# A change to a kernel

A Trainium2 kernel in raw Bass. Each change is traced through the code before it is run; then its result is given, and at the end why.

## The inputs

From the reference program:

~~~python
D_MODEL = 1024
BATCH = 1
SEQ = 512
DEPTH = 2
D_CONV = D_MODEL
CONV_WIDTH = 3
RET_HEADS = 4
RET_QK_DIM = 128
RET_V_DIM = 256
RET_QK = RET_HEADS * RET_QK_DIM
RET_V = RET_HEADS * RET_V_DIM
CHUNK = 128
ROPE_BASE = 10000.0
D_FF = 4 * D_MODEL
EPS = 1e-6
MAX_START = 1024
IN_SIZES = (D_CONV, D_CONV, D_CONV, RET_QK, RET_QK, RET_V, RET_V, D_MODEL, D_MODEL)
D_IN = 3 * D_CONV + 2 * RET_QK + 2 * RET_V + 2 * D_MODEL
DEPTH_2 = 1
GRID_W = 64
CTX_LEN = 256
N_MIXERS = 2
N_MOD = 6
NORM_EPS = 1e-6
NA_HEADS = 16
NA_HEAD_DIM = D_MODEL // NA_HEADS
NA_WIN_H = 8
NA_WIN_W = 16
HY_FILTER_WIDTH = 64
HY_EMB_DIM = 33
HY_BANDS = (HY_EMB_DIM - 1) // 2
HY_SHORT_WIDTH = 3
HY_DECAY_TARGET = 1e-2
HY_SHORT_DECAY_PCT = 0.3
HY_LONG_DECAY_PCT = 1.5
D_FF_2 = 2816
FFN_CONV_WIDTH = 3
_drawn_inputs = setup_inputs
def setup_inputs(seed=0):
    out = dict(first_inputs(seed))
    for name, value in second_inputs(seed + 1).items():
        if name != "x":
            out[name + "_2"] = value
    return out
def setup_inputs(seed=0):
    import zlib
    import numpy as np
    out = dict(_drawn_inputs(seed))
    spreads = {}
    factors = {'ret_norm': 6.576,
     'norm_final': 2.727,
     'l0_norm1_2': 7.842,
     'l0_na_q_gain_2': 8.0,
     'l0_na_k_gain_2': 8.0,
     'l0_na_rpb_2': 8.0,
     'l0_ffn_conv_b_2': 31.567,
     'l0_norm2_2': 8.0}
    for name, (base, spread) in spreads.items():
        noise = np.random.default_rng([zlib.crc32(name.encode()), seed]).standard_normal(out[name].shape)
        drawn = base * np.exp(spread * noise) if base else spread * noise
        out[name] = __import__('jax').numpy.asarray(drawn.astype(out[name].dtype))
    for name, factor in factors.items():
        out[name] = (out[name] * factor).astype(out[name].dtype)
    return out
~~~

## The kernel

This version passes the check below. Parts that the changes do not touch are left out, as marked.

~~~python
from contextlib import ExitStack
import numpy as np
import concourse.bass as bass
from concourse import mybir
F32 = mybir.dt.float32
F32R = mybir.dt.float32r
I32 = mybir.dt.int32
ACT = mybir.ActivationFunctionType
ALU = mybir.AluOpType
AX_X = mybir.AxisListType.X
P = 128
D = 1024
DT = D // P
S = 512
# ... lines 15 to 18 left out
RH, RQK, RV = 4, 128, 256
TOK = S // P
# ... lines 21 to 54 left out
MOD_TILES = 6 * DT
MOD_LAYER = MOD_TILES // DEPTH
MOD_GROUP = MOD_LAYER // FF_GROUPS
MOD_CTX = 2 * DT * MOD_GROUP // MOD_TILES
MOD_REST = MOD_GROUP - MOD_CTX
MOD_GROUPS = MOD_TILES // MOD_GROUP
MOD_ORDER = [t for g in range(MOD_GROUPS) for t in
             [g * MOD_CTX + s for s in range(MOD_CTX)] + [2 * DT + g * MOD_REST + s for s in range(MOD_REST)]]
CTX = 256
GRID_W, GRID_H = 64, S // 64
NH, HD = 16, 64
WIN = 16
CT = CTX // P
# ... lines 68 to 93 stand in the diff
MASKED = 1e30
BIG = 3e38
FF2 = 2816
FF2_T = FF2 // P
FF2_GROUPS = [8, 8, 6]
ATT_JOB = DEPTH * LAYER_JOBS
# ... lines 100 to 114 left out
PAR_KG = PAR_QG + 1
# ... lines 116 to 118 left out
PAR_BCTX = PAR_BMOD + 2 * MOD_TILES
PAR_FREQ = PAR_BCTX + 4 * DT
PAR_COND = PAR_FREQ + 1
PARAMS = -(-(PAR_COND + 2 * DT) // 8) * 8
HALF_PI = float(np.pi / 2)
PI_LOW = 3.1415925
INV_2PI = float(1.0 / (2.0 * np.pi))
TWO_PI_1 = 6.28125
TWO_PI_2 = 1.9350051879882812e-03
TWO_PI_3 = float(2 * np.pi - 6.28125 - 1.9350051879882812e-03)
ROUND_MAGIC = 12582912.0
def build(nc, x, ctx_in, weights, mod_weights, params, positions, decay, key_mask, rpb, block_ones, ident, out):
# ... lines 131 to 133 left out
    with ctx:
        sem = lambda name: ctx.enter_context(nc.semaphore(name))
        KB = 1024
        base = -(-nc.sbuf_base // 64) * 64
        def at(name, offset, shape, dt=F32):
            return nc.alloc_sbuf_tensor_at(name, [P, *shape], dt, offset=base + offset)
# ... lines 140 to 142 left out
        X = at("X", 0, [DT, S])
# ... lines 144 to 152 left out
        par = at("par", 204 * KB, [PARAMS])
        ones = at("ones", 204 * KB + 4 * PARAMS, [P])
        mod = at("mod", 204 * KB + 4 * PARAMS + 512, [2 * MOD_TILES])
        cond = at("cond", 204 * KB + 4 * PARAMS + 512 + 8 * MOD_TILES, [DT, 2])
        eps = at("eps", 204 * KB + 4 * PARAMS + 512 + 8 * MOD_TILES + 64, [1])
        small = at("small", 204 * KB + 4 * PARAMS + 512 + 8 * MOD_TILES + 96, [8])
        mod_ctx = at("mod_ctx", 204 * KB + 4 * PARAMS + 512 + 8 * MOD_TILES + 320, [4 * DT])
        E = at("E", 104 * KB, [4, S])
        ROOT, SUMSQ = 2, 3
# ... lines 162 to 165 left out
        V_hi = at("V_hi", 80 * KB, [TOK, RH * RV], F32R)
        V_lo = at("V_lo", 96 * KB, [TOK, RH * RV], F32R)
        z_pos = at("z_pos", 124 * KB, [S], I32)
        z = at("z", 48 * KB, [2, S + 4])
        HC_hi = at("HC_hi", 80 * KB, [DT, CTX], F32R)
        HC_lo = at("HC_lo", 88 * KB, [DT, CTX], F32R)
        HC_lo_f = at("HC_lo_f", 88 * KB, [DT, CTX])
        ctx_sb = at("ctx_sb", 96 * KB, [DT, CTX])
# ... lines 174 to 203 stand in the diff
        w_hi_ready = sem("w_hi_ready")
        w_lo_ready = sem("w_lo_ready")
        jobs_done = sem("jobs_done")
        bank_free = sem("bank_free")
        tiles_ready = sem("tiles_ready")
        v_banks = sem("v_banks")
# ... lines 210 to 239 left out
        item_ready = sem("item_ready")
        v_mm = sem("v_mm")
        v_ready = sem("v_ready")
        bias_ready = sem("bias_ready")
        s_ready = sem("s_ready")
        min_ready = sem("min_ready")
# ... lines 246 to 252 stand in the diff
        conv_ready = sem("conv_ready")
        out_stored = sem("out_stored")
        block = ctx.enter_context(nc.Block())
        @block.sync
        def _(sp):
            sp.dma_start(X[:, :, :], x).then_inc(in_loaded, 16)
# ... lines 259 to 269 left out
        def _(pool):
            def low(n, q):
                pool.wait_ge(w_hi_ready, n + 1)
                nc.gpsimd.tensor_tensor(w_lo[:, q, :], w_raw[:, q, :], w_hi[:, q, :].bitcast(F32),
                                        ALU.subtract).then_inc(w_lo_ready, 1)
            def low_rounds(first, last):
                with pool.Fori(first, last) as i:
# ... lines 277 to 280 left out
            with pool.Fori(0, QUARTERS // 2) as b:
                for half in range(2):
                    for s in range(QT_JOBS):
                        low(b * (2 * QT_JOBS) + (ATT_JOB + half * QT_JOBS + s), (half * QT_JOBS + s) % RING)
                    for hh in range(QT_HEADS):
                        head = b * (2 * QT_HEADS) + (half * QT_HEADS + hh)
                        side = hh % 2
# ... lines 288 to 295 stand in the diff
                                toeplitz[:, side, t:t + n], ALU.subtract)
                        last.then_inc(bias_ready, 1)
            low_rounds(WO_ROUND, ROUNDS)
        @block.tensor
        def _(pe):
            def product(dst, w, xs, start, stop):
                for a, (l, r) in enumerate(((0, 0), (0, 1), (1, 0))):
                    mm = nc.tensor.matmul(dst, w[l], xs[r], start=start and a == 0, stop=stop and a == 2)
                return mm
            def job(n, q, hi, lo, tiles, kt=DT):
                pe.wait_ge(w_lo_ready, n + 1)
                pe.wait_ge(bank_free, n + 1)
                for k in range(kt):
                    if tiles is not None:
                        pe.wait_ge(tiles_ready, tiles + (k + 1))
                    mm = product(ps[:, q, :], (w_hi[:, q, k * P:(k + 1) * P], w_lo[:, q, k * P:(k + 1) * P]),
                                 (hi[:, k, :], lo[:, k, :]), k == 0, k == kt - 1)
                mm.then_inc(jobs_done, 1)
            def jobs(n0, count, hi, lo, tiles, kt=DT, before=None):
                with pe.Fori(0, count // RING) as i:
                    for q in range(RING):
                        if before is not None and q == 0:
                            pe.wait_ge(*before)
                        job(n0 + i * RING + q, q, hi, lo, tiles, kt)
# ... lines 320 to 323 left out
            def value_jobs(n0, tiles):
                for i in range(V_JOBS // RING):
                    pe.wait_ge(w_lo_ready, n0 + (i + 1) * RING)
                    for t in range(TOK):
                        n = n0 + i * RING + t
                        pe.wait_ge(bank_free, n + 1)
                        for k in range(DT):
                            mm = product(
# ... lines 332 to 334 left out
                        if t < TOK - 1:
                            mm.then_inc(v_banks, 1)
                    mm.then_inc(jobs_done, RING)
            def attention(L):
                pe.wait_ge(tiles_ready, L * LAYER_TILES + TILE_OG)
                def scores(u):
                    h, j = divmod(u, TOK)
                    if u >= 2:
                        pe.wait_ge(st_ready, L * 16 + (u - 1))
                    k_tile = slice(j * P, (j + 1) * P)
                    product(ps[:, 4 + u % 2, 0:S - j * P], (A_hi[:, RH + h, k_tile], A_lo[:, RH + h, k_tile]),
                            (A_hi[:, h, j * P:S], A_lo[:, h, j * P:S]), True, True).then_inc(sc_ready, 1)
                def values(u):
                    h, j = divmod(u, TOK)
# ... lines 349 to 352 left out
                    for t in range(2):
                        v = slice((2 * h + t) * P, (2 * h + t + 1) * P)
                        mm = product(ps[:, O_BANK + t, j * P:S], (V_hi[:, j, v], V_lo[:, j, v]),
                                     (ST[:, u % 3, 0, 0:n], ST[:, u % 3, 1, 0:n]), j == 0, j == TOK - 1)
                    mm.then_inc(pv_done, 1)
# ... lines 358 to 362 left out
                units = RH * TOK
                scores(0)
                for u in range(units):
                    if u + 1 < units:
                        scores(u + 1)
                    values(u)
                    if u % TOK == 1 and u > TOK:
                        variance(u // TOK - 1)
# ... lines 371 to 375 left out
            with pe.Fori(0, DEPTH) as L:
# ... lines 377 to 398 left out
                with pe.Fori(0, FF_GROUPS // 2) as g2:
                    for half, (hi, lo) in enumerate(((A_hi, A_lo), (C_hi, C_lo))):
# ... lines 401 to 403 left out
                        jobs(ng + DT, DT, hi, lo, tiles + TILE_FF + g2 * (2 * DT) + half * DT)
# ... lines 405 to 408 left out
                        for s in range(MOD_CTX):
                            mm = nc.tensor.matmul(ps[:, MOD_BANK, bass.ds((g * MOD_CTX + s + MOD_LAYER) * 2, 2)],
                                                  ctx_acc[:, s, :], ones[:, 0:2], start=True, stop=True)
                        mm.then_inc(mod_used, 1)
# ... lines 413 to 415 left out
            nc.tensor.matmul(ps[:, MOD_BANK, 0:CTX], ones[:, :], ctx_sum[:, :], start=True,
                             stop=True).then_inc(ctx_ms_ready, 1)
            def quarter(b, half):
# ... lines 419 to 422 left out
                def head_sums(i):
                    width = CTX if i in (2, 4) else S
# ... lines 425 to 427 left out
                    nc.tensor.matmul(ps[:, 4 + i % 2, 0:width], block_sb[:, :], prob[:, i % 2, 0:width],
                                     start=True, stop=True).then_inc(hn_ready, 1)
                def ctx_keys(s, t):
                    q = slot(s)
                    pe.wait_ge(w_lo_ready, n0 + (s + 1))
                    for k in range(DT):
                        pe.wait_ge(hc_ready, k + 1)
                        mm = product(ps[:, 6 + t, 0:CTX],
                                     (w_hi[:, q, k * P:(k + 1) * P], w_lo[:, q, k * P:(k + 1) * P]),
                                     (HC_hi[:, k, :], HC_lo[:, k, :]), k == 0, k == DT - 1)
                    mm.then_inc(kc_mm, 1)
                def values():
                    pe.wait_ge(w_lo_ready, n0 + QT_JOBS)
                    pe.wait_ge(item_ready, item0 + 2)
                    q = slot(2 * QT_TILES)
                    for tile in range(7):
                        if tile == 4:
                            pe.wait_ge(hn_root, item0 + ITEMS)
                            pe.wait_ge(kc_read, (b * 2 + half) * QT_TILES + 2)
                        for k in range(DT):
                            if tile < len(V_STARTS):
                                toks = slice(V_STARTS[tile], V_STARTS[tile] + P)
                                w = (H_hi[:, k, toks], H_lo[:, k, toks])
                            else:
                                toks = slice((tile - 5) * P, (tile - 4) * P)
                                w = (HC_hi[:, k, toks], HC_lo[:, k, toks])
                            mm = product(ps[:, 4 + tile // 2, (tile % 2) * V_COLS:(tile % 2 + 1) * V_COLS], w,
                                         [x[:, q:q + 2, k * P:(k + 1) * P] for x in (w_hi, w_lo)], k == 0, k == DT - 1)
                        if tile % 2:
                            mm.then_inc(v_mm, 1)
                    mm.then_inc(jobs_done, 2)
# ... lines 459 to 472 left out
                values()
                unit0 = (b * 2 + half) * QT_UNITS
                head0 = (b * 2 + half) * QT_HEADS
                pe.wait_ge(item_ready, item0 + ITEMS)
                pe.wait_ge(v_ready, (b * 2 + half) * 4 + 4)
                def scores(u):
# ... lines 479 to 519 stand in the diff
                    quarter(b, half)
            jobs(WO_ROUND * RING, DT, A_hi, A_lo, None)
            norm_sum(2 * DEPTH + 2)
            n, tile = FF2_ROUND * RING, ATT_TILE + 2 * DT
            for g, kt in enumerate(FF2_GROUPS):
                hi, lo = ((A_hi, A_lo), (B_hi, B_lo))[g % 2]
                jobs(n, 2 * kt, H_hi, H_lo, ATT_TILE + DT)
                jobs(n + 2 * kt, DT, hi, lo, tile, kt)
# ... lines 528 to 530 left out
        def _(act):
# ... lines 532 to 534 left out
            def ahead(r, q):
# ... lines 536 to 541 left out
                nc.scalar.activation(w_hi[:, s, :], w_raw[:, s, :], ACT.Copy).then_inc(w_hi_ready, 1)
# ... lines 543 to 557 left out
            def root(v):
                act.wait_ge(ms_ready, v + 1)
                nc.scalar.activation(E[:, ROOT, :], ps[:, NORM_BANK, :], ACT.Sqrt, bias=eps[:, :],
                                     scale=1.0 / D).then_inc(rt_ready, 1)
# ... lines 562 to 565 left out
            for q in range(RING - 1):
                act.wait_ge(w_loaded[q], 16)
                nc.scalar.activation(w_hi[:, q, :], w_raw[:, q, :], ACT.Copy).then_inc(w_hi_ready, 1)
            with act.Fori(0, DEPTH) as L:
# ... lines 570 to 572 left out
                for h in range(RH):
                    act.wait_ge(pv_done, L * (RH * TOK) + TOK * (h + 1))
                    for t in range(2):
                        nc.scalar.activation(Clf[:, 2 * h + t, :], ps[:, O_BANK + t, :], ACT.Copy)
# ... lines 577 to 579 left out
                    nc.scalar.activation(Af[:, h, :], ps[:, h, :], ACT.Sqrt, bias=eps[:, :],
                                         scale=1.0 / RV).then_inc(dev_ready, 1)
# ... lines 582 to 584 left out
                def conv_in(r, i, s):
                    if s % 3 == 0:
                        evacuate(r, s % RING, ACT.Copy, Cf[:, s % RING, :])
# ... lines 588 to 602 left out
            act.dma_start(ident_sb[:, :], ident).then_inc(late_loaded, 16)
            for side in range(2):
                act.dma_start(toeplitz[:, side, :], rpb[side]).then_inc(toep_loaded[side], 16)
# ... lines 606 to 608 left out
            nc.scalar.activation(ctx_root[:, :], ps[:, MOD_BANK, 0:CTX], ACT.Sqrt, bias=eps[:, :],
                                 scale=1.0 / D).then_inc(ctx_rt_ready, 1)
            def quarter(b, half):
                r0 = b * (2 * QT_JOBS // RING) + ATT_ROUND
                item0 = b * (2 * ITEMS) + half * ITEMS
                unit0 = (b * 2 + half) * QT_UNITS
# ... lines 615 to 617 left out
                def squares(i):
                    s, is_ctx = ((0, False), (1, False), (2, True), (2, False), (3, True), (3, False))[i]
                    if is_ctx:
                        t = s - 2
                        act.wait_ge(kc_mm, (b * 2 + half) * QT_TILES + (t + 1))
                        src, width = ps[:, 6 + t, 0:CTX], CTX
                    else:
                        r, q = place(s)
                        act.wait_ge(jobs_done, r * RING + (q + 1 + RING))
                        src, width = ps[:, q, :], S
                    if i >= 2:
                        act.wait_ge(hn_ready, item0 + (i - 1))
                    nc.scalar.activation(prob[:, i % 2, 0:width], src, ACT.Square).then_inc(sq_ready, 1)
                def head_roots(i):
                    width = CTX if i in (2, 4) else S
                    act.wait_ge(hn_ready, item0 + (i + 1))
                    if i >= 2:
                        act.wait_ge(item_ready, item0 + (i - 1))
# ... lines 636 to 649 stand in the diff
                squares(1)
                head_roots(0)
                squares(2)
                head_roots(1)
                ahead(*place(2))
                squares(3)
                head_roots(2)
                squares(4)
                head_roots(3)
                squares(5)
                head_roots(4)
                head_roots(5)
# ... lines 662 to 671 stand in the diff
                        act.wait_ge(bias_ready, head + 1)
                        act.dma_start(toeplitz[:, side, :], rpb[head + 2]).then_inc(toep_loaded[side], 16)
            with act.Fori(0, QUARTERS // 2) as b:
                for half in range(2):
                    quarter(b, half)
            phase(WO_ROUND, DT // RING)
            root(2 * DEPTH + 2)
            r, m0 = FF2_ROUND, 0
            for g, kt in enumerate(FF2_GROUPS):
                def gate(r, i, s):
# ... lines 682 to 685 left out
                    nc.scalar.activation(gated[:, t, 1:S + 1], ps[:, s, :], ACT.Copy).then_inc(ev_ready, 1)
                    m = i * 2 + (m0 + t)
                    act.wait_ge(conv_ready, m + 1)
                    nc.scalar.activation(conv[:, t, :], conv[:, t, :], ACT.Gelu,
                                         bias=par[:, bass.ds(m + PAR_CB2, 1)]).then_inc(ev_ready, 1)
# ... lines 691 to 701 left out
        def _(dve):
            fence = dve.drain
            V = nc.vector
            def split(whole, hi, lo, ready=tiles_ready):
                fence()
                V.tensor_copy(hi, whole)
                fence()
                V.tensor_tensor(lo, whole, hi.bitcast(F32), ALU.subtract).then_inc(ready, 1)
# ... lines 710 to 713 left out
            def sum_squares(m, first):
                fence()
                V.tensor_tensor(E[:, 0, :], X[:, m, :], X[:, m, :], ALU.mult)
                fence()
                if first:
                    return V.tensor_copy(E[:, SUMSQ, :], E[:, 0, :])
                return V.tensor_tensor(E[:, SUMSQ, :], E[:, SUMSQ, :], E[:, 0, :], ALU.add)
            def norm(v, gain):
                dve.wait_ge(rt_ready, v + 1)
                V.reciprocal(E[:, ROOT, :], E[:, ROOT, :])
                fence()
                for m in range(DT):
                    V.scalar_tensor_tensor(out=Hlf[:, m, :], in0=X[:, m, :], scalar=gain(m),
                                           in1=E[:, ROOT, :], op0=ALU.mult, op1=ALU.mult)
                    split(Hlf[:, m, :], H_hi[:, m, :], H_lo[:, m, :])
            def add_to_stream(r, i, q, squares=False, first=False):
                job_done(r, q)
                m = i * RING + q
                add = V.tensor_tensor(X[:, m, :], X[:, m, :], ps[:, q, :], ALU.add)
                add.then_inc(bank_free, 1)
                if squares:
                    return sum_squares(m, first)
# ... lines 736 to 743 left out
            fence()
            V.tensor_scalar(Cf[:, 0, :], Cf[:, 0, :], par[:, PAR_FREQ:PAR_FREQ + 1], None, ALU.mult)
            for which, shift in ((0, 0.25), (1, 0.0)):
                fence()
                V.tensor_scalar(Cf[:, 1, :], Cf[:, 0, :], INV_2PI, shift, ALU.mult, ALU.add)
                fence()
                V.tensor_scalar(Cf[:, 1, :], Cf[:, 1, :], ROUND_MAGIC, None, ALU.add)
                fence()
                V.tensor_scalar(Cf[:, 1, :], Cf[:, 1, :], -ROUND_MAGIC, None, ALU.add)
                fence()
                V.scalar_tensor_tensor(out=Cf[:, 2, :], in0=Cf[:, 1, :], scalar=-TWO_PI_1, in1=Cf[:, 0, :],
                                       op0=ALU.mult, op1=ALU.add)
                fence()
                V.scalar_tensor_tensor(out=Cf[:, 3, :], in0=Cf[:, 1, :], scalar=-TWO_PI_2, in1=Cf[:, 2, :],
                                       op0=ALU.mult, op1=ALU.add)
                fence()
                V.scalar_tensor_tensor(out=Cf[:, 2, :], in0=Cf[:, 1, :], scalar=-TWO_PI_3, in1=Cf[:, 3, :],
                                       op0=ALU.mult, op1=ALU.add)
                fence()
                if which == 0:
                    V.tensor_scalar(Cf[:, 2, :], Cf[:, 2, :], HALF_PI, None, ALU.add)
                    fence()
# ... lines 766 to 773 left out
            with dve.Fori(0, DEPTH) as L:
# ... lines 775 to 788 left out
                for i in range(V_JOBS // RING):
                    for t in range(TOK):
                        if t < TOK - 1:
                            dve.wait_ge(v_banks, (L * (V_JOBS // RING) + i) * (TOK - 1) + (t + 1))
                        else:
                            job_done(r + (JOB_V // RING + i), t)
                        bank = ps[:, t, :].rearrange("p (h v) -> p h v", v=RV)
# ... lines 796 to 803 left out
                        cols = slice(i * 512, (i + 1) * 512)
                        split(Cf[:, 0, :], V_hi[:, t, cols], V_lo[:, t, cols])
                for u in range(RH * TOK):
                    h, j = divmod(u, TOK)
                    n = S - j * P
                    dve.wait_ge(sc_ready, L * (RH * TOK) + (u + 1))
                    if u >= 3:
                        dve.wait_ge(pv_done, L * (RH * TOK) + (u - 2))
# ... lines 812 to 834 left out
                with dve.Fori(0, DT // RING) as i:
                    for t in range(RING):
# ... lines 837 to 857 left out
                        split(Blf[:, m, :], B_hi[:, m, :], B_lo[:, m, :])
                with dve.Fori(0, PAIR_JOBS // RING) as i:
                    for q in range(0, RING, 2):
# ... lines 861 to 864 left out
                        fence()
                        V.tensor_tensor(Alf[:, m, :], Cf[:, 4, :], Alf[:, m, :], ALU.add)
                        split(Alf[:, m, :], A_hi[:, m, :], A_lo[:, m, :])
# ... lines 868 to 872 left out
                def ff_up(n_ev, hi, lo, lo_f):
                    with dve.Fori(0, DT // RING) as i:
                        for q in range(RING):
# ... lines 876 to 878 left out
                            split(lo_f[:, m, :], hi[:, m, :], lo[:, m, :])
# ... lines 880 to 889 left out
                def mod_sums(g):
                    dve.wait_ge(mod_loaded, (L * FF_GROUPS + g + 1) * 16)
                    for who, tiles, acc in ((1, MOD_CTX, ctx_acc[:, :, :]), (0, MOD_GROUP, mod_w[:, :, 0:P])):
                        V.tensor_scalar(acc, mod_w[:, 0:tiles, 0:P], cond[:, 0, who:who + 1], None, ALU.mult)
                        for k in range(1, DT):
                            fence()
                            last = V.scalar_tensor_tensor(out=acc, in0=mod_w[:, 0:tiles, k * P:(k + 1) * P],
                                                          scalar=cond[:, k, who:who + 1], in1=acc,
                                                          op0=ALU.mult, op1=ALU.add)
# ... lines 899 to 907 left out
                V.tensor_tensor(mod[:, bass.ds(lanes, 2 * MOD_LAYER)], ps[:, MOD_BANK, 0:2 * MOD_LAYER],
                                par[:, bass.ds(lanes + PAR_BMOD, 2 * MOD_LAYER)], ALU.add)
                lanes = L * (2 * DT)
                V.tensor_tensor(mod_ctx[:, bass.ds(lanes, 2 * DT)], ps[:, MOD_BANK, 2 * MOD_LAYER:2 * MOD_LAYER + 2 * DT],
                                par[:, bass.ds(lanes + PAR_BCTX, 2 * DT)], ALU.add)
            def by_column(ap):
                return ap.rearrange("p (r c) -> p c r", c=GRID_W)
            def in_columns(ap):
                return ap.rearrange("p (c r) -> p c r", r=GRID_H)
# ... lines 917 to 931 left out
            for a, (which, who, gain) in enumerate(((SC1, 0, PAR_N1), (SC1, 1, PAR_N1), (SC2, 0, PAR_N2))):
                fence()
                tiles = MOD_CTX if which < 2 else MOD_REST
                V.scalar_tensor_tensor(out=gains[:, a * DT:(a + 1) * DT].rearrange("p (g s) -> p g s", s=tiles),
                                       in0=all_of(which, who), scalar=1.0,
                                       in1=par[:, gain:gain + DT].rearrange("p (g s) -> p g s", s=tiles),
                                       op0=ALU.add, op1=ALU.mult)
            V.tensor_scalar(gains[:, 3 * DT:3 * DT + 1], par[:, PAR_QG:PAR_QG + 1], -HD ** -0.5, None, ALU.mult)
            dve.wait_ge(rt_ready, 2 * DEPTH + 1)
            V.reciprocal(E[:, ROOT, :], E[:, ROOT, :])
            fence()
# ... lines 943 to 945 left out
                last = sum_squares(m, m == 0)
            last.then_inc(ss_ready, 1)
            dve.wait_ge(late_loaded, 16 * LATE)
            V.tensor_tensor(ctx_sq[:, :, :].rearrange("p k t -> p (k t)"), ctx_sb[:, :, :].rearrange("p k t -> p (k t)"),
                            ctx_sb[:, :, :].rearrange("p k t -> p (k t)"), ALU.mult)
            fence()
# ... lines 952 to 957 stand in the diff
                dve.wait_ge(rt_ready, v + 1)
                V.reciprocal(E[:, ROOT, :], E[:, ROOT, :])
                fence()
                for m in range(DT):
                    src, rstd, dst = X[:, m, :], E[:, ROOT, :], Hlf[:, m, :]
                    if columns_order:
                        src, rstd, dst = by_column(src), by_column(rstd), in_columns(dst)
                    V.scalar_tensor_tensor(out=dst, in0=src, scalar=gains[:, gain0 + m:gain0 + m + 1], in1=rstd,
                                           op0=ALU.mult, op1=ALU.mult)
                    fence()
                    V.tensor_scalar(Hlf[:, m, :], Hlf[:, m, :], vector(shift, m), None, ALU.add)
                    split(Hlf[:, m, :], H_hi[:, m, :], H_lo[:, m, :])
            adaptive(2 * DEPTH + 1, 0, SH1, True)
            dve.wait_ge(ctx_rt_ready, 1)
            V.reciprocal(ctx_root[:, :], ctx_root[:, :])
            fence()
            for m in range(DT):
                V.scalar_tensor_tensor(out=HC_lo_f[:, m, :], in0=ctx_sb[:, m, :], scalar=gains[:, DT + m:DT + m + 1],
                                       in1=ctx_root[:, :], op0=ALU.mult, op1=ALU.mult)
                fence()
                V.tensor_scalar(HC_lo_f[:, m, :], HC_lo_f[:, m, :], vector(SH1, m, 1), None, ALU.add)
                split(HC_lo_f[:, m, :], HC_hi[:, m, :], HC_lo[:, m, :], hc_ready)
            def quarter(b, half):
                r0 = b * (2 * QT_JOBS // RING) + ATT_ROUND
                item0 = b * (2 * ITEMS) + half * ITEMS
                unit0 = (b * 2 + half) * QT_UNITS
                q_gain, k_gain = gains[:, 3 * DT:3 * DT + 1], par[:, PAR_KG:PAR_KG + 1]
# ... lines 985 to 1022 stand in the diff
                    dve.wait_ge(o_ready, (b * 2 + half) * QT_HEADS + (hh + 1))
                    V.tensor_copy(A_hi[rows, m, :], ps[rows, 2 + hh % 2, :])
                    fence()
                    V.tensor_tensor(A_lo[rows, m, :], ps[rows, 2 + hh % 2, :], A_hi[rows, m, :].bitcast(F32),
                                    ALU.subtract).then_inc(o_split, 1)
                for i in range(ITEMS):
                    item(i)
                for pair_ in range(4):
                    first, count = 2 * pair_, 2 if pair_ < 3 else 1
                    n = count * V_COLS
                    if pair_ < 3:
# ... lines 1034 to 1055 stand in the diff
                    quarter(b, half)
            for i in range(DT // RING):
                for q in range(RING):
                    m = i * RING + q
                    job_done(WO_ROUND + i, q)
                    V.scalar_tensor_tensor(out=by_column(X[:, m, :]), in0=in_columns(ps[:, q, :]), scalar=vector(G1, m),
                                           in1=by_column(X[:, m, :]), op0=ALU.mult, op1=ALU.add).then_inc(bank_free, 1)
# ... lines 1063 to 1068 left out
            for g, kt in enumerate(FF2_GROUPS):
                hi, lo, lo_f = ((A_hi, A_lo, Alf), (B_hi, B_lo, Blf))[g % 2]
                with dve.Fori(0, 2 * kt // RING) as i:
                    for t in range(2):
                        m = i * 2 + (m0 + t)
                        col = lambda tap: par[:, bass.ds(m + (PAR_CONV2 + tap * FF2_T), 1)]
                        fence()
                        dve.wait_ge(ev_ready, m * 2 + (ATT_EV + 1))
                        V.tensor_scalar(conv[:, t, :], gated[:, t, 1:S + 1], col(1), None, ALU.mult)
                        fence()
                        V.scalar_tensor_tensor(out=conv[:, t, :], in0=gated[:, t, 0:S], scalar=col(0), in1=conv[:, t, :],
                                               op0=ALU.mult, op1=ALU.add)
                        fence()
                        V.scalar_tensor_tensor(out=conv[:, t, :], in0=gated[:, t, 2:S + 2], scalar=col(2),
                                               in1=conv[:, t, :], op0=ALU.mult, op1=ALU.add).then_inc(conv_ready, 1)
# ... lines 1084 to 1087 left out
                        split(lo_f[:, k, :], hi[:, k, :], lo[:, k, :])
                r += 2 * kt // RING
                m0 += kt
                for i in range(DT // RING):
                    for q in range(RING):
                        m = i * RING + q
                        job_done(r + i, q)
                        add = V.scalar_tensor_tensor(out=X[:, m, :], in0=ps[:, q, :], scalar=vector(G2, m),
                                                     in1=X[:, m, :], op0=ALU.mult, op1=ALU.add)
                        add.then_inc(bank_free, 1)
# ... lines 1098 to 1101 left out
def columns(v):
    return np.ascontiguousarray(v.reshape(-1, P).T)
def hybrid_stream(w_in, w_conv_out, w_ret_out, w_o, w_up, w_down):
    t = tiles_of(w_in)
    conv_b, conv_c, conv_u = t[0:DT], t[DT:2 * DT], t[2 * DT:3 * DT]
    at = 3 * DT
# ... lines 1108 to 1111 left out
    both = lambda *parts: np.stack(parts, 1).reshape(-1, P, D)
# ... lines 1113 to 1116 left out
    return np.concatenate(blocks)
def decay_table():
    log_gamma = np.log1p(-np.exp2(-5.0 - np.arange(RH)))
    rel = np.arange(S)[None, :] - np.arange(P)[:, None]
    t = np.where(rel >= 0, np.exp(log_gamma[:, None, None] * np.maximum(rel, 0)), 0.0) * RQK ** -0.5
    return np.ascontiguousarray(t.transpose(1, 0, 2).astype(np.float32))
def stream_of_features(x):
    return np.ascontiguousarray(x.T.reshape(-1, P, x.shape[0]).transpose(1, 0, 2))
def attention_stream(w_qkv, w_o, w_up, w_down):
# ... lines 1126 to 1129 left out
    for i in range(QUARTERS):
        t = slice(i * QT_TILES, (i + 1) * QT_TILES)
        blocks += [q[t], k[t], v[t]]
    blocks.append(tiles_of(w_o))
    m = 0
    for kt in FF2_GROUPS:
        blocks.append(np.stack([g[m:m + kt], a[m:m + kt]], 1).reshape(-1, P, D))
        down = tiles_of(w_down[m * P:(m + kt) * P])
        blocks.append(np.pad(down, ((0, 0), (0, 0), (0, D - down.shape[2]))))
        m += kt
    return np.concatenate(blocks)
def key_masks():
# ... lines 1142 to 1150 stand in the diff
    cq, rq = np.arange(P) // GRID_H, np.arange(P) % GRID_H
    cl, rk = np.arange(REACH) // GRID_H - reach_left, np.arange(REACH) % GRID_H
    wide = np.pad(rpb, ((0, 2), (0, 0), (P // GRID_H, P // GRID_H + REACH_COLS)))
    dr = rk[None, :] - rq[:, None] + GRID_H - 1
    dc = cl[None, :] - cq[:, None] + WIN - 1 + P // GRID_H
    return np.ascontiguousarray(wide[:, dr, dc])
def parameters(a):
    layers = [np.concatenate([columns(a["norm_mix"][l]), columns(a["norm_mlp"][l]), columns(a["ret_norm"][l]),
                              columns(a["conv_w"][l].reshape(-1))], 1) for l in range(DEPTH)]
    half = RQK // 2
    freq = (np.float32(ROPE_BASE) ** (-np.arange(half, dtype=np.float32) / np.float32(half))).astype(np.float32)
    cond = np.stack([columns(a["c_2"][0]), columns(a["c_ctx_2"])], 2).reshape(P, -1)
    parts = layers + [
        columns(a["norm_final"]), columns(a["l0_norm1_2"]), columns(a["l0_norm2_2"]),
        np.tile(a["l0_na_q_gain_2"], 2)[:, None], np.tile(a["l0_na_k_gain_2"], 2)[:, None],
        columns(a["l0_ffn_conv_w_2"].reshape(-1)), columns(a["l0_ffn_conv_b_2"]),
        np.repeat(columns(a["l0_b_mod_2"])[:, MOD_ORDER], 2, axis=1),
        np.repeat(columns(a["l0_b_mod_2"])[:, :2 * DT], 2, axis=1), np.tile(freq, 2)[:, None], cond]
    p = np.concatenate(parts, 1)
    return np.pad(p, ((0, 0), (0, PARAMS - p.shape[1])))
def kernel(**inputs):
    import concourse.bacc as bacc
    from concourse.bass_utils import run_bass_kernel_spmd
    a = {k: np.asarray(v) for k, v in inputs.items()}
    blocks = [hybrid_stream(*(a[n][l] for n in ("w_in", "w_conv_out", "w_ret_out", "w_o", "w_up", "w_down")))
              for l in range(DEPTH)]
    blocks.append(attention_stream(a["l0_na_w_qkv_2"], a["l0_na_w_o_2"], a["l0_ffn_w_up_2"], a["l0_ffn_w_down_2"]))
    mod_blocks = tiles_of(a["l0_w_mod_2"])[MOD_ORDER].reshape(-1, MOD_GROUP, P, D).transpose(0, 2, 1, 3)
    head_rows = np.arange(P) // HD
    arrays = {
        "x": stream_of_features(a["x"][0]),
        "context": stream_of_features(a["ctx_2"][0]),
        "weights": np.concatenate(blocks),
        "mod_weights": np.ascontiguousarray(mod_blocks),
        "params": parameters(a),
        "positions": np.ascontiguousarray(np.broadcast_to(a["positions"], (P, S))),
# ... lines 1187 to 1189 left out
        "block_ones": (head_rows[:, None] == head_rows[None, :]).astype(np.float32),
        "identity": np.eye(P, dtype=np.float32),
    }
    nc = bacc.Bacc("TRN2", target_bir_lowering=False, num_devices=1)
    args = [nc.dram_tensor(name, v.shape, mybir.dt.from_np(v.dtype), kind="ExternalInput").ap()
            for name, v in arrays.items()]
    out = nc.dram_tensor("out", (P, DT, S), F32, kind="ExternalOutput").ap()
    build(nc, *args, out)
    got = run_bass_kernel_spmd(nc, [arrays], core_ids=[0]).results[0]["out"]
    return np.ascontiguousarray(got.transpose(2, 1, 0).reshape(1, S, D))
~~~

## The check

Each version is built for the chip and then run in the instruction-level simulator with its race detector on. The run must end, and the outputs must be finite and agree with the reference within bounds. A version can fail by a data race, a semaphore race, a deadlock, NaN or inf, wrong values, a read of memory that it has not written, or a refusal by the build. The simulator fills memory that was never written with NaN and refuses most reads of bytes that still belong to an earlier tile.

## Change 1, to the kernel above

~~~diff
--- before.py
+++ after.py
@@ -68,26 +68,24 @@
 QUARTERS = 4
 QT_TILES = DT // QUARTERS
 QT_HEADS = NH // QUARTERS
-KEY0 = [0, 64, 192, 320]
-KEYS = [192, 256, 256, 192]
+KEYS = 256
+KEY0 = [0, 64, 192, 256]
 KIND = [0, 1, 1, 2]
-KIND_KEYS = [192, 256, 192]
-MASKS = sum(KIND_KEYS)
-MASK_OFF = [0, KIND_KEYS[0], KIND_KEYS[0] + KIND_KEYS[1]]
-BIAS_OFF = [off + CTX * kind for kind, off in enumerate(MASK_OFF)]
-BIAS_LEN = MASKS + 3 * CTX
+REAL = [slice(0, 192), slice(0, KEYS), slice(64, KEYS)]
+REAL_KEYS = [s.stop - s.start for s in REAL]
+MASKS = sum(REAL_KEYS)
+MASK_OFF = [0, REAL_KEYS[0], REAL_KEYS[0] + REAL_KEYS[1]]
+UNIT_KEYS = KEYS + CTX
+BIAS_LEN = 3 * UNIT_KEYS
 REACH_COLS = 32
 REACH = REACH_COLS * GRID_H
-TOEPLITZ_OFF = [REACH - KIND_KEYS[0], 0, 0]
+TOEPLITZ_OFF = [REACH - 192, 0, 0]
 V_STARTS = [0, 64, 192, 320, 384]
 VA, VB, VC, VD, VE, VX0, VX1 = range(7)
 V_COLS = QT_TILES * P
-CHUNKS = [
-    [(0, VA, slice(0, 64)), (64, VB, slice(0, P))],
-    [(0, VB, slice(0, P)), (128, VC, slice(0, P))],
-    [(0, VC, slice(0, P)), (128, VD, slice(0, P))],
-    [(0, VD, slice(0, P)), (64, VE, slice(64, P))],
-]
+CHUNK_COLS = [[KEYS, KEYS + P, 64, 0], [KEYS, KEYS + P, 0, 128], [KEYS, KEYS + P, 128, 0], [KEYS, KEYS + P, 64, 128]]
+SHARED_V = [VB, VD]
+OWN_V = [[(VA, slice(0, 64)), (VC, slice(0, P))], [(VC, slice(0, P)), (VE, slice(64, P))]]
 QT_JOBS = 3 * QT_TILES
 QT_UNITS = QT_HEADS * TOK
 ITEMS = 3 * QT_TILES
@@ -174,30 +172,27 @@
         q_hi = at("q_hi", 96 * KB, [QT_TILES, S], F32R)
         q_lo = at("q_lo", 100 * KB, [QT_TILES, S], F32R)
         q_lo_f = at("q_lo_f", 100 * KB, [QT_TILES, S])
-        k_hi = at("k_hi", 104 * KB, [QT_TILES, S], F32R)
-        k_lo = at("k_lo", 108 * KB, [QT_TILES, S], F32R)
-        k_lo_f = at("k_lo_f", 108 * KB, [QT_TILES, S])
-        kc_hi = at("kc_hi", 112 * KB, [QT_TILES, CTX], F32R)
-        kc_lo = at("kc_lo", 114 * KB, [QT_TILES, CTX], F32R)
-        kc_lo_f = at("kc_lo_f", 114 * KB, [QT_TILES, CTX])
-        v_hi = at("v_hi", 116 * KB, [7, V_COLS], F32R)
-        v_lo = at("v_lo", 123 * KB, [7, V_COLS], F32R)
-        prob = at("prob", 130 * KB, [2, S])
-        pt_hi = at("pt_hi", 134 * KB, [S], F32R)
-        pt_lo = at("pt_lo", 136 * KB, [S], F32R)
-        head_root = at("head_root", 134 * KB, [2, S])
+        k_hi = at("k_hi", 104 * KB, [QT_TILES * (S + CTX) + S - CTX], F32R)
+        k_lo = at("k_lo", 110 * KB, [QT_TILES * (S + CTX) + S - CTX], F32R)
+        k_lo_f = at("k_lo_f", 110 * KB, [QT_TILES * (S + CTX) + S - CTX])
+        v_sb = at("v_sb", 116 * KB, [7, V_COLS])
+        prob = at("prob", 123 * KB, [3, S])
+        pt = at("pt", 129 * KB, [2, 4, 2, P])
+        head_root = at("head_root", 129 * KB, [2, S])
         toeplitz = at("toeplitz", 138 * KB, [2, REACH])
         mask_sb = at("mask_sb", 140 * KB, [MASKS])
         block_sb = at("block_sb", 140 * KB + 4 * MASKS, [P])
         ident_sb = at("ident_sb", 141 * KB + 4 * MASKS, [P])
         bias = at("bias", 192 * KB, [2, BIAS_LEN])
         ctx_sq = at("ctx_sq", 116 * KB, [DT, CTX])
-        ctx_sum = at("ctx_sum", 124 * KB, [CTX])
-        ctx_root = at("ctx_root", 125 * KB, [CTX])
+        ctx_sum = at("ctx_sum", 135 * KB, [CTX])
+        ctx_root = at("ctx_root", 136 * KB, [CTX])
         gated = at("gated", 112 * KB, [2, S + 2])
         conv = at("conv", 120 * KB, [2, S])
         gains = at("gains", 204 * KB + 4 * PARAMS + 512 + 8 * MOD_TILES + 128, [3 * DT + 8])
-        stat = at("stat", 204 * KB + 4 * PARAMS + 512 + 8 * MOD_TILES + 256, [8])
+        stat = at("stat", 204 * KB + 4 * PARAMS + 512 + 8 * MOD_TILES + 256, [12])
+        MIN, SUM, INV, IDLE = 0, 3, 6, 9
+        SCORE_BANKS, TURN_BANKS = (4, 5, 0), (6, 7, 1)
         ps = ctx.enter_context(nc.psum_tensor("ps", [P, 8, 512], F32))
         NORM_BANK, MOD_BANK, O_BANK = 4, 5, 6
         w_loaded = [sem(f"w_loaded{q}") for q in range(RING)]
@@ -246,7 +241,6 @@
         exp_ready = sem("exp_ready")
         prob_ready = sem("prob_ready")
         turned = sem("turned")
-        pt_hi_ready = sem("pt_hi_ready")
         pt_ready = sem("pt_ready")
         o_ready = sem("o_ready")
         o_split = sem("o_split")
@@ -288,8 +282,8 @@
                         pool.wait_ge(toep_loaded[side], (b * QT_HEADS + (half * QT_HEADS + hh) // 2 + 1) * 16)
                         pool.wait_ge(min_ready, head * TOK + TOK)
                         for kind in range(3):
-                            n = KIND_KEYS[kind]
-                            o = BIAS_OFF[kind]
+                            n = REAL_KEYS[kind]
+                            o = kind * UNIT_KEYS + REAL[kind].start
                             t = TOEPLITZ_OFF[kind]
                             last = nc.gpsimd.tensor_tensor(
                                 bias[:, side, o:o + n], mask_sb[:, MASK_OFF[kind]:MASK_OFF[kind] + n],
@@ -479,41 +473,42 @@
                     hh, i = divmod(u, TOK)
                     t, rows = hh // 2, slice(HD * (hh % 2), HD * (hh % 2) + HD)
                     qs = (q_hi[rows, t, i * P:(i + 1) * P], q_lo[rows, t, i * P:(i + 1) * P])
-                    n, keys = KEYS[i], slice(KEY0[i], KEY0[i] + KEYS[i])
-                    bank = 4 + u % 2
-                    product(ps[:, bank, 0:n], qs, (k_hi[rows, t, keys], k_lo[rows, t, keys]), True, True)
-                    product(ps[:, bank, n:n + CTX], qs, (kc_hi[rows, t, :], kc_lo[rows, t, :]), True,
-                            True).then_inc(s_ready, 1)
+                    step = S - KEY0[i]
+                    first = t * (S + CTX) + KEY0[i]
+                    ks = [x[rows, first:first + 2 * step].rearrange("p (a n) -> p a n", n=step)[:, :, 0:KEYS]
+                          for x in (k_hi, k_lo)]
+                    product(ps[:, SCORE_BANKS[u % 3], :], qs, ks, True, True).then_inc(s_ready, 1)
                 def turn(u):
-                    i = u % TOK
                     pe.wait_ge(prob_ready, unit0 + (u + 1))
-                    starts = [c[0] for c in CHUNKS[i]] + [KEYS[i], KEYS[i] + P]
-                    for c, at_col in enumerate(starts):
-                        mm = nc.tensor.transpose(ps[:, 6 + u % 2, c * P:(c + 1) * P],
-                                                 prob[:, u % 2, at_col:at_col + P], ident_sb[:, :])
+                    for c, at_col in enumerate(CHUNK_COLS[u % TOK]):
+                        mm = nc.tensor.transpose(ps[:, TURN_BANKS[u % 3], c * P:(c + 1) * P],
+                                                 prob[:, u % 3, at_col:at_col + P], ident_sb[:, :])
                     mm.then_inc(turned, 1)
-                def weigh(u):
-                    hh, i = divmod(u, TOK)
+                def weigh(pair_):
+                    hh, side = divmod(pair_, TOK // 2)
                     cols = slice((hh // 2) * P, (hh // 2 + 1) * P)
-                    pe.wait_ge(pt_ready, unit0 + (u + 1))
-                    if i == 0 and hh >= 2:
+                    pe.wait_ge(pt_ready, unit0 + 2 * pair_ + 2)
+                    if side == 0 and hh >= 2:
                         pe.wait_ge(o_split, head0 + (hh - 1))
-                    parts = [(2, VX0, slice(0, P)), (3, VX1, slice(0, P))]
-                    parts += [(c, tile, rows) for c, (_, tile, rows) in enumerate(CHUNKS[i])]
-                    for a, (c, tile, rows) in enumerate(parts):
-                        mm = product(ps[:, 2 + hh % 2, i * P:(i + 1) * P], (v_hi[rows, tile, cols], v_lo[rows, tile, cols]),
-                                     (pt_hi[rows, c * P:(c + 1) * P], pt_lo[rows, c * P:(c + 1) * P]),
-                                     a == 0, a == len(parts) - 1)
-                    if i == TOK - 1:
+                    o0 = side * 2 * P
+                    buf = pair_ % 2
+                    for c, tile in enumerate((VX0, VX1, SHARED_V[side])):
+                        nc.tensor.matmul(ps[:, 2 + hh % 2, o0:o0 + 2 * P], v_sb[:, tile, cols],
+                                         pt[:, buf, c, :, :].rearrange("p t n -> p (t n)"), start=c == 0, stop=False)
+                    for t, (tile, rows) in enumerate(OWN_V[side]):
+                        mm = nc.tensor.matmul(ps[:, 2 + hh % 2, o0 + t * P:o0 + (t + 1) * P], v_sb[rows, tile, cols],
+                                              pt[rows, buf, 3, t, :], start=False, stop=t == 1)
+                    if side == TOK // 2 - 1:
                         mm.then_inc(o_ready, 1)
                 scores(0)
+                scores(1)
                 for u in range(QT_UNITS):
-                    if u + 1 < QT_UNITS:
-                        scores(u + 1)
-                    if u:
-                        weigh(u - 1)
+                    if u + 2 < QT_UNITS:
+                        scores(u + 2)
                     turn(u)
-                weigh(QT_UNITS - 1)
+                    if u and u % 2 == 0:
+                        weigh(u // 2 - 1)
+                weigh(QT_UNITS // 2 - 1)
                 pe.wait_ge(o_split, head0 + QT_HEADS)
             with pe.Fori(0, QUARTERS // 2) as b:
                 for half in range(2):
@@ -636,14 +631,16 @@
                     nc.scalar.activation(head_root[:, i % 2, 0:width], ps[:, 4 + i % 2, 0:width], ACT.Sqrt,
                                          bias=eps[:, :], scale=1.0 / HD).then_inc(hn_root, 1)
                 def exponentials(u):
-                    n = KEYS[u % TOK] + CTX
+                    s = u % 3
                     act.wait_ge(min_ready, unit0 + (u + 1 + 2 * TOK))
-                    nc.scalar.activation(prob[:, u % 2, 0:n], prob[:, u % 2, 0:n], ACT.Exp,
-                                         bias=stat[:, u % 2:u % 2 + 1], scale=-1.0,
-                                         accum_out=stat[:, 2 + u % 2:3 + u % 2]).then_inc(exp_ready, 1)
-                def turned_hi(u):
+                    nc.scalar.activation(prob[:, s, :], prob[:, s, :], ACT.Exp,
+                                         bias=stat[:, MIN + s:MIN + s + 1], scale=-1.0,
+                                         accum_out=stat[:, SUM + s:SUM + s + 1]).then_inc(exp_ready, 1)
+                def copy_turned(u):
                     act.wait_ge(turned, unit0 + (u + 1))
-                    nc.scalar.activation(pt_hi[:, :], ps[:, 6 + u % 2, :], ACT.Copy).then_inc(pt_hi_ready, 1)
+                    nc.scalar.activation(pt[:, (u // 2) % 2, :, u % 2, :],
+                                         ps[:, TURN_BANKS[u % 3], :].rearrange("p (c n) -> p c n", n=P),
+                                         ACT.Copy).then_inc(pt_ready, 1)
                 ahead(*place(0))
                 squares(0)
                 ahead(*place(1))
@@ -662,10 +659,11 @@
                 for s in (3, 4, 5):
                     ahead(*place(s))
                 exponentials(0)
+                exponentials(1)
                 for u in range(QT_UNITS):
-                    if u + 1 < QT_UNITS:
-                        exponentials(u + 1)
-                    turned_hi(u)
+                    if u + 2 < QT_UNITS:
+                        exponentials(u + 2)
+                    copy_turned(u)
                     if u % TOK == TOK - 1:
                         head = b * (2 * QT_HEADS) + (half * QT_HEADS + u // TOK)
                         side = (u // TOK) % 2
@@ -952,6 +950,9 @@
             V.tensor_reduce(ctx_sum[:, :], ctx_sq[:, :, :].rearrange("p k t -> p t k"), AX_X,
                             ALU.add).then_inc(ctx_ss_ready, 1)
             V.memset(bias[:, :, :], 0.0)
+            fence()
+            V.memset(bias[:, :, REAL[0].stop:KEYS], MASKED)
+            V.memset(bias[:, :, 2 * UNIT_KEYS:2 * UNIT_KEYS + REAL[2].start], MASKED)
             dve.drain()
             dve.sem_inc(min_ready, 2 * TOK)
             def adaptive(v, gain0, shift, columns_order):
@@ -985,38 +986,35 @@
                 def item(i):
                     s, is_ctx = ((0, False), (1, False), (2, True), (2, False), (3, True), (3, False))[i]
                     t = s % 2
-                    whole, hi, lo = ((q_lo_f, q_hi, q_lo) if s < 2 else (kc_lo_f, kc_hi, kc_lo) if is_ctx
-                                     else (k_lo_f, k_hi, k_lo))
                     width = CTX if is_ctx else S
+                    first = t * (S + CTX) + (S if is_ctx else 0)
+                    whole, hi, lo = ([a[:, t, :] for a in (q_lo_f, q_hi, q_lo)] if s < 2 else
+                                     [a[:, first:first + width] for a in (k_lo_f, k_hi, k_lo)])
                     n = half * QT_JOBS + s
                     src = ps[:, 6 + t, 0:CTX] if is_ctx else ps[:, n % RING, :]
                     dve.wait_ge(hn_root, item0 + (i + 1))
                     V.reciprocal(head_root[:, i % 2, 0:width], head_root[:, i % 2, 0:width])
                     fence()
-                    mul = V.scalar_tensor_tensor(out=whole[:, t, :], in0=src, scalar=q_gain if s < 2 else k_gain,
+                    mul = V.scalar_tensor_tensor(out=whole, in0=src, scalar=q_gain if s < 2 else k_gain,
                                                  in1=head_root[:, i % 2, 0:width], op0=ALU.mult, op1=ALU.mult)
                     mul.then_inc(kc_read if is_ctx else bank_free, 1)
-                    split(whole[:, t, :], hi[:, t, :], lo[:, t, :], item_ready)
+                    split(whole, hi, lo, item_ready)
                 def least(u):
                     hh, i = divmod(u, TOK)
-                    n, o = KEYS[i] + CTX, BIAS_OFF[KIND[i]]
+                    s, o = u % 3, KIND[i] * UNIT_KEYS
                     if i == 0:
                         dve.wait_ge(bias_ready, (b * 2 + half) * QT_HEADS + (hh + 1))
                     dve.wait_ge(s_ready, unit0 + (u + 1))
-                    V.memset(stat[:, 6 + u % 2:7 + u % 2], 0.0)
-                    V.tensor_tensor_reduce(prob[:, u % 2, 0:n], ps[:, 4 + u % 2, 0:n], bias[:, hh % 2, o:o + n],
-                                           1.0, BIG, ALU.add, ALU.min, stat[:, u % 2:u % 2 + 1]).then_inc(min_ready, 1)
+                    V.memset(stat[:, IDLE + s:IDLE + s + 1], 0.0)
+                    V.tensor_tensor_reduce(prob[:, s, :], ps[:, SCORE_BANKS[s], :], bias[:, hh % 2, o:o + UNIT_KEYS],
+                                           1.0, BIG, ALU.add, ALU.min, stat[:, MIN + s:MIN + s + 1]).then_inc(min_ready, 1)
                 def divide(u):
-                    n = KEYS[u % TOK] + CTX
+                    s = u % 3
                     dve.wait_ge(exp_ready, unit0 + (u + 1))
-                    V.reciprocal(stat[:, 4 + u % 2:5 + u % 2], stat[:, 2 + u % 2:3 + u % 2])
+                    V.reciprocal(stat[:, INV + s:INV + s + 1], stat[:, SUM + s:SUM + s + 1])
                     fence()
-                    V.tensor_scalar(prob[:, u % 2, 0:n], prob[:, u % 2, 0:n], stat[:, 4 + u % 2:5 + u % 2], None,
+                    V.tensor_scalar(prob[:, s, :], prob[:, s, :], stat[:, INV + s:INV + s + 1], None,
                                     ALU.mult).then_inc(prob_ready, 1)
-                def turned_lo(u):
-                    dve.wait_ge(pt_hi_ready, unit0 + (u + 1))
-                    V.tensor_tensor(pt_lo[:, :], ps[:, 6 + u % 2, :], pt_hi[:, :].bitcast(F32),
-                                    ALU.subtract).then_inc(pt_ready, 1)
                 def output(hh):
                     rows = slice(HD * (hh % 2), HD * (hh % 2) + HD)
                     m = (b * 2 + half) * QT_TILES + hh // 2
@@ -1034,22 +1032,19 @@
                         dve.wait_ge(v_mm, (b * 2 + half) * 3 + (pair_ + 1))
                     else:
                         dve.wait_ge(jobs_done, (b * 2 + half) * QT_JOBS + (ATT_JOB + QT_JOBS + RING))
-                    hi = v_hi[:, first:first + count, :].rearrange("p a v -> p (a v)")
-                    lo = v_lo[:, first:first + count, :].rearrange("p a v -> p (a v)")
-                    V.tensor_copy(hi, ps[:, 4 + pair_, 0:n])
-                    fence()
-                    V.tensor_tensor(lo, ps[:, 4 + pair_, 0:n], hi.bitcast(F32), ALU.subtract).then_inc(v_ready, 1)
+                    V.tensor_copy(v_sb[:, first:first + count, :].rearrange("p a v -> p (a v)"),
+                                  ps[:, 4 + pair_, 0:n]).then_inc(v_ready, 1)
                 dve.drain().then_inc(bank_free, 2)
                 least(0)
+                least(1)
+                divide(0)
                 for u in range(QT_UNITS):
+                    if u + 2 < QT_UNITS:
+                        least(u + 2)
                     if u + 1 < QT_UNITS:
-                        least(u + 1)
-                    divide(u)
-                    if u:
-                        turned_lo(u - 1)
-                    if u % TOK == 1 and u > TOK:
+                        divide(u + 1)
+                    if u % TOK == 2 and u > TOK:
                         output(u // TOK - 1)
-                turned_lo(QT_UNITS - 1)
                 output(QT_HEADS - 1)
             with dve.Fori(0, QUARTERS // 2) as b:
                 for half in range(2):
@@ -1142,9 +1137,9 @@
     masks = []
     for tile, kind in ((0, 0), (1, 1), (3, 2)):
         qc = tile * (P // GRID_H) + np.arange(P) // GRID_H
-        kc = (KEY0[tile] + np.arange(KEYS[tile])) // GRID_H
+        kc = (KEY0[tile] + np.arange(KEYS)) // GRID_H
         first = np.clip(qc - WIN // 2, 0, GRID_W - WIN)[:, None]
-        masks.append(np.where((kc >= first) & (kc < first + WIN), 0.0, MASKED))
+        masks.append(np.where((kc >= first) & (kc < first + WIN), 0.0, MASKED)[:, REAL[kind]])
     return np.concatenate(masks, 1).astype(np.float32)
 def toeplitz_biases(rpb):
     reach_left = WIN // 2
~~~

### Trace

1. Hunks in diff order.
 - Constants: `KEYS` becomes 256 and `KEY0` [0, 64, 192, 256]; `REAL`, `UNIT_KEYS` = 512, `CHUNK_COLS`, `SHARED_V` and `OWN_V` are new.
 - Buffers: `k_hi`/`k_lo` absorb the context keys; `v_sb`, three-slot `prob`, `pt`, `head_root`; `ctx_sum`/`ctx_root` move; `stat` grows to 12; score banks 4, 5, 0 and turn banks 6, 7, 1.
 - Semaphore: `pt_hi_ready` goes.
 - Pool: bias offsets.
 - PE: one score product, `turn` over three banks, `weigh` per pair, new loop order.
 - ACT: `exponentials` two ahead, `copy_turned`.
 - DVE: two MASKED memsets, flat k slices in `item`, new `least`/`divide`, no `turned_lo`, v copy without a split.
 - Host: `key_masks`.

2. Space. `k_hi` has 2*768+256 = 1792 elements, 7 KiB from 104 KiB, so by declaration it runs past 110 KiB where `k_lo` begins, and `k_lo` runs past 116 KiB into `v_sb`. Is the overlap touched? The largest slice is t=1, i=0: first 768, step 512, slice 768:1792, then `[:, :, 0:KEYS]` keeps 768..1023 and 1280..1535. Item writes end at 768+512+256 = 1536. Accesses stop at 6 KiB exactly, at 110 and 116 KiB; the tail only makes the slice legal.

3. Other spans: `v_sb` 116–123, `prob` 123–129, `pt` 2*4*2*128*4 = 8 KiB, 129–137, `toeplitz` from 138. `bias` is 2*1536*4 = 12288 bytes, 192–204 KiB, ending where `par` starts. `stat` spans +256..+304, below `mod_ctx` at +320. Earlier owners of 135–137 and 203–204 KiB are partly in left-out lines, so that handover cannot be checked.

4. Does early `prob` collide with context work? `squares(0)` may write 123–125 KiB while DVE runs the `HC` loop. That loop reads `ctx_root`, now 136–137 KiB, and `ctx_sb`. `ctx_sq` (116–124) was last read by the reduce, which precedes the drain and `adaptive`, whose tiles the q jobs consume. `head_root` 129–133 also misses 135–137. Closed.

5. Score geometry. For i=1, t=0: step 448, slice 64:960, giving keys 64..319 and 512..767, the latter the context keys. For i=3: step 256, keys 256..511 then 512..767. The 3-D moving operand against a 512-column output has the same form as `x[:, q:q + 2, ...]` in `values()`; 512 fp32 fill one bank, the limit of the Trainium skill's PSUM page. Both operands use the same 64 `rows`.

6. Are keys and values paired correctly? V tiles start at 0, 64, 192, 320, 384.
 - Unit 0: columns 64 → VB (keys 64..191), 0 → VA rows 0..63.
 - Unit 1: 0 → VB, 128 → VC (192..319).
 - Unit 2: 128 → VD (320..447), 0 → VC.
 - Unit 3: 64 → VD, 128 → keys 384..511, VE rows 64..127 = 448..511.
 Every real key is covered once. The skipped keys, 192..255 for unit 0 and 256..319 for unit 3, must have probability zero.

7. They do: after `memset(bias, 0.0)` and `fence()`, MASKED fills 192:256 and 1024:1088. Pool writes 0:192, 512:768 and 1088:1280, disjoint from these; context columns 256:512, 768:1024 and 1280:1536 stay 0. The drain precedes `sem_inc(min_ready, 8)`, and Pool's first wait is 4. For head 2 the wait is 12 = 8 + four units of head 0, so side 0 is no longer read. `key_masks` yields 192+256+192 = 640 = `MASKS` columns.

8. Score banks. `scores` has no wait of its own; can `scores(u+2)` overwrite a bank being read? It reuses the bank of u-1 and follows `turn(u-1)`, which waited for `prob_ready` of u-1, after `least(u-1)`. `scores(2)` takes bank 0, last used by items; `item_ready, item0 + ITEMS` and the fences inside `split` cover that read. Closed.

9. Turn banks. `turn(u)` reuses the bank of u-3. At u=3, `weigh(0)` issued at u=2 waited for `pt_ready` 2, so copy 0 is done. At u=4 the same wait covers copy 1. At u=9, `weigh(3)` at u=8 waited for 8 copies; unit 6 is needed. At u=14, `weigh(5)` at u=12 waited for 12, covering unit 11. Bank 1 at u=2 was read by items already finished. No reader is pending.

10. `prob` slots. `least(u+2)` overwrites the slot that `turn(u-1)` read. It waits for `s_ready` of u+2, from a matmul issued after `turn(u-1)`; the skill's tensor engine page states that matmuls start and complete in program order. `least(3)` thus follows `turn(0)`. `stat` MIN is rewritten after `divide(u-1)` waited for `exp_ready`; `exponentials(u+2)` writes SUM after `min_ready` of u+2, which follows the reciprocal and fence of `divide(u-1)`.

11. `pt` reuse. `copy_turned(4)` writes buffer 0, read by `weigh(0)`. PE issues `weigh(0)` at u=2, before `turn(4)`, whose `turned` ACT awaits. `weigh(7)` waits for 16 copies. In the next quarter `head_root` overlays buffer 0; its `hn_ready` comes from a matmul after all `weigh` calls.

12. Accumulation. `weigh` starts at c=0 with a start that clears the whole bank's bits. Side 0 is complete before side 1 starts, so the clear loses no sum. The three 256-column matmuls set bits on the side; the two own ones add to disjoint halves. All have M=128, so all quadrants are covered. A 64-row matmul beside a 128-row one shares rows, so they are not separate row tiles running concurrently. Both operands are plain F32, as `ctx_acc` against `ones` is, so dropping the splits costs no precision.

13. Deadlock? DVE's `output(0)` at u=6 needs `weigh(1)`, issued at PE u=4, which needs `prob_ready` 5 and `pt_ready` 4; `divide(4)` ran at DVE u=3. `weigh(4)` at PE u=10 needs `output(0)`; `weigh(6)` at u=14 needs `output(1)`, run at DVE u=10, whose `least(12)` needs only `scores(12)`, issued before `weigh(4)`. `output(2)` at u=14 needs `weigh(5)` from PE u=12. `least(8)` needs bias of head 2: the toeplitz load is issued by ACT at u=3, after `exponentials(5)`, which needs only head 1. All move.

14. Quarter boundary. Bank 0 last holds unit 14, read by `least(14)` before `turn(14)`; bank 1 is read by `copy_turned(14)`, which `weigh(7)` awaits; banks 2 and 3 are covered by `o_split`. `squares(0)` overwrites `prob` slot 0 after ACT saw `turned` 16. `v_sb` is rewritten after DVE saw the last `o_ready`. Every consumer of the removed `pt_hi_ready` that is printed is gone with it.

15. No printed line yields a fault. The riskiest access is `turn(u)` into a bank of three with no direct wait, closed by `pe.wait_ge(pt_ready, unit0 + 2 * pair_ + 2)` in the preceding `weigh`. Residual doubt lies in the left-out owners of the moved bytes. The forecast is a pass.

Verdict before the run: it passes the check (chance of passing: 84 in 100).

### Result

The version passed the check.

## Why change 1 passed

A near version read memory that it had not written, or went out of bounds:

~~~text
RuntimeError: Attempt to read data for sbuf tensor k_runs_hi_97 (id: 54) accessed memory that's potentially conflicting with
  - k_hi_94 (line 137, 
~~~

From that version to this one:

~~~diff
--- before.py
+++ after.py
@@ -173,9 +173,7 @@
         q_lo = at("q_lo", 100 * KB, [QT_TILES, S], F32R)
         q_lo_f = at("q_lo_f", 100 * KB, [QT_TILES, S])
-        k_hi = at("k_hi", 104 * KB, [QT_TILES, S + CTX], F32R)
-        k_lo = at("k_lo", 110 * KB, [QT_TILES, S + CTX], F32R)
-        k_lo_f = at("k_lo_f", 110 * KB, [QT_TILES, S + CTX])
-        k_runs_hi = at("k_runs_hi", 104 * KB, [QT_TILES * (S + CTX) + S - CTX], F32R)
-        k_runs_lo = at("k_runs_lo", 110 * KB, [QT_TILES * (S + CTX) + S - CTX], F32R)
+        k_hi = at("k_hi", 104 * KB, [QT_TILES * (S + CTX) + S - CTX], F32R)
+        k_lo = at("k_lo", 110 * KB, [QT_TILES * (S + CTX) + S - CTX], F32R)
+        k_lo_f = at("k_lo_f", 110 * KB, [QT_TILES * (S + CTX) + S - CTX])
         v_sb = at("v_sb", 116 * KB, [7, V_COLS])
         prob = at("prob", 123 * KB, [3, S])
@@ -479,5 +477,5 @@
                     first = t * (S + CTX) + KEY0[i]
                     ks = [x[rows, first:first + 2 * step].rearrange("p (a n) -> p a n", n=step)[:, :, 0:KEYS]
-                          for x in (k_runs_hi, k_runs_lo)]
+                          for x in (k_hi, k_lo)]
                     product(ps[:, SCORE_BANKS[u % 3], :], qs, ks, True, True).then_inc(s_ready, 1)
                 def turn(u):
@@ -990,6 +988,7 @@
                     t = s % 2
                     width = CTX if is_ctx else S
-                    cols = slice(S, S + CTX) if is_ctx else slice(0, S)
-                    whole, hi, lo = (a[:, t, cols] for a in ((q_lo_f, q_hi, q_lo) if s < 2 else (k_lo_f, k_hi, k_lo)))
+                    first = t * (S + CTX) + (S if is_ctx else 0)
+                    whole, hi, lo = ([a[:, t, :] for a in (q_lo_f, q_hi, q_lo)] if s < 2 else
+                                     [a[:, first:first + width] for a in (k_lo_f, k_hi, k_lo)])
                     n = half * QT_JOBS + s
                     src = ps[:, 6 + t, 0:CTX] if is_ctx else ps[:, n % RING, :]
~~~

The weakest place is the key read that takes window and context keys in one operand. It needs a run of `2 * step` elements: for t=1 and KEY0 0 it is 768:1792, past the 1536 written. What holds it is `k_hi = at("k_hi", 104 * KB, [QT_TILES * (S + CTX) + S - CTX], F32R)`, with `item` writing `a[:, first:first + width]` of that same tensor. `[:, :, 0:KEYS]` then reads only 768..1023 and 1280..1535, all written under `k_hi`; the padding 1536..1791, lying over `k_lo`, is never accessed.

The near version kept `k_hi` as `[QT_TILES, S + CTX]` for the writes and read the same bytes through a second tensor, `k_runs_hi`, which nothing in the printed difference writes. The message says the read for `k_runs_hi_97` is potentially conflicting with `k_hi_94`. The rule comes from the message and the stated check: in the simulator most reads, this matmul's among them, must go through the tensor that last wrote the bytes. `k_lo_f` and `k_lo` also share bytes, yet `split` writes `lo` under its own name before `scores` reads it. On a chip the address would be the same; not run.

The trace in hindsight. The forecast was right. Step 2 decided the extents: 1792 declared, last access 1535. It did not state that writer and reader share the name `k_hi`, the point on which the near version fell; step 15 named the turn banks as riskiest instead.
Step 13 is false in "`least(12)` needs only `scores(12)`": with i == 0 it also waits for `bias_ready` of head 3. That closes: ACT issues head 3's toeplitz load at u=7, and Pool's `min_ready` wait of 16 is 8 plus units 0 to 7.
Step 12's precision claim leans on `ctx_acc`, whose declaration is left out. Step 3 left the owners of 135–137 and 203–204 KiB open; the pass settles that in the simulator.

To carry over. When a change reads several written pieces through one wider view, check that the accessed elements are all written and that the read uses the tensor name that wrote them, since a second name over the same bytes was refused here.
